# A change to a kernel

A Trainium2 kernel in raw Bass. Each change is traced through the code before it is run; then its result is given, and at the end why.

## The inputs

From the reference program:

~~~python
D_MODEL = 1024
BATCH = 1
SEQ = 512
DEPTH = 1
CHUNK = 64
EPS = 1e-6
ROPE_THETA = 10000.0
NEG_INF = -1e30
ATT_HEADS = 8
ATT_KV_HEADS = 2
ATT_HEAD_DIM = D_MODEL // ATT_HEADS
WINDOW = 128
WINDOW_CHUNKS = WINDOW // CHUNK
RET_HEADS = D_MODEL // 256
RET_QK_DIM = 256
RET_V_DIM = 512
PEER_HEADS = 8
N_KEYS = 128
N_EXPERTS = N_KEYS * N_KEYS
PEER_QUERY_DIM = 256
PEER_TOPK = 16
PEER_TOKEN_BLOCK = 128
PLE_DIM = 256
ATT_Q_W = ATT_HEADS * ATT_HEAD_DIM
ATT_KV_W = ATT_KV_HEADS * ATT_HEAD_DIM
RET_QK_W = RET_HEADS * RET_QK_DIM
RET_V_W = RET_HEADS * RET_V_DIM
IN_SPLITS = (ATT_Q_W, ATT_KV_W, ATT_KV_W, RET_QK_W, RET_QK_W, RET_V_W, RET_V_W, D_MODEL, D_MODEL)
IN_W = sum(IN_SPLITS)
kernel_name = "hybrid_swa_retention_peer_block"
_drawn_inputs = setup_inputs
def setup_inputs(seed: int = 0) -> dict:
    key = jax.random.key(seed)
    ks = jax.random.split(key, 20)
    f32 = jnp.float32
    nrm = lambda k, shape, scale: jax.random.normal(k, shape, f32) * scale
    gain = lambda k, shape: 1.0 + 0.02 * jax.random.normal(k, shape, f32)
    return {
        "x": nrm(ks[0], (BATCH, SEQ, D_MODEL), 1.0),
        "p": nrm(ks[1], (DEPTH, BATCH, SEQ, PLE_DIM), 1.0),
        "mix_norm": gain(ks[2], (DEPTH, D_MODEL)),
        "w_in": nrm(ks[3], (DEPTH, D_MODEL, IN_W), D_MODEL ** -0.5),
        "attn_sinks": nrm(ks[4], (DEPTH, ATT_HEADS), 1.0),
        "w_o_att": nrm(ks[5], (DEPTH, ATT_Q_W, D_MODEL), ATT_Q_W ** -0.5),
        "w_o_ret": nrm(ks[6], (DEPTH, RET_V_W, D_MODEL), RET_V_W ** -0.5),
        "w_out": nrm(ks[7], (DEPTH, D_MODEL, D_MODEL), D_MODEL ** -0.5),
        "ffn_norm": gain(ks[8], (DEPTH, D_MODEL)),
        "w_peer_query": nrm(ks[9], (DEPTH, D_MODEL, PEER_HEADS * PEER_QUERY_DIM), D_MODEL ** -0.5),
        "peer_sub_keys": nrm(ks[10], (DEPTH, 2, N_KEYS, PEER_QUERY_DIM // 2), (PEER_QUERY_DIM // 2) ** -0.5),
        "peer_down": nrm(ks[11], (DEPTH, N_EXPERTS, D_MODEL), D_MODEL ** -0.5),
        "peer_up": nrm(ks[12], (DEPTH, N_EXPERTS, D_MODEL), PEER_HEADS ** -0.5),
        "ple_norm": gain(ks[13], (DEPTH, D_MODEL)),
        "w_ple_gate": nrm(ks[14], (DEPTH, D_MODEL, D_MODEL), D_MODEL ** -0.5),
        "w_ple_proj": nrm(ks[15], (DEPTH, PLE_DIM, D_MODEL), PLE_DIM ** -0.5),
        "final_norm": gain(ks[16], (D_MODEL,)),
    }
def setup_inputs(seed=0):
    import zlib
    import numpy as np
    out = dict(_drawn_inputs(seed))
    spreads = {}
    factors = {'attn_sinks': 8.0, 'ple_norm': 38.508, 'final_norm': 8.173}
    for name, (base, spread) in spreads.items():
        noise = np.random.default_rng([zlib.crc32(name.encode()), seed]).standard_normal(out[name].shape)
        drawn = base * np.exp(spread * noise) if base else spread * noise
        out[name] = __import__('jax').numpy.asarray(drawn.astype(out[name].dtype))
    for name, factor in factors.items():
        out[name] = (out[name] * factor).astype(out[name].dtype)
    return out
~~~

## The kernel

This version passes the check below. Parts that the changes do not touch are left out, as marked.

~~~python
from contextlib import ExitStack
import numpy as np
import concourse.bass as bass
from concourse import mybir
F32 = mybir.dt.float32
F32R = mybir.dt.float32r
# ... lines 7 to 13 stand in the diff
PH, NKEY, TOPK = 8, 128, 16
PLE = 256
NEG = -1e30
P = 128
KT = D // P
TT = S // P
LOWEST = -3.0e38
AQ0, AK0, AV0 = 0, AH * ADH, AH * ADH + AKV * ADH
# ... lines 22 to 54 left out
UNIT = {k: n for n, k in enumerate(UNITS)}
DN0, UP0 = UNIT[("dn", 0)], UNIT[("up", 0)]
LEAD = 5
# ... lines 58 to 81 left out
for _k in OUT:
    if _k[0] in ("rv", "rg"):
        LAST_UNIT[_k] = UNIT[(_k[0], 4 * _k[1] + 3)]
    elif _k[0] == "wor":
        LAST_UNIT[_k] = UNIT[("wor", 4 * _k[1] + _k[2] // 2)]
    elif _k[0] == "av":
        LAST_UNIT[_k] = UNIT[("av", 1)]
    elif _k[0] == "pp":
# ... lines 90 to 93 left out
for _k, _n in OUT.items():
    if _k[0] in ("rv", "rg"):
        _units = range(LAST_UNIT[_k] - 3, LAST_UNIT[_k] + 1)
    elif _k[0] == "av":
        _units = range(LAST_UNIT[_k] - 1, LAST_UNIT[_k] + 1)
    else:
        _units = [LAST_UNIT[_k]]
# ... lines 101 to 144 stand in the diff
    return False, s if s < NMAIN else s - NX
def up_unit_of(n):
    return 15 * n // 16
FETCH_DOWN, FETCH_UP, ADD_UP_AT = {}, {}, {}
for _s, _u in enumerate(FETCH_AT):
    FETCH_DOWN.setdefault(DN0 + _u, []).append(_s)
for _n in range(NPAIR):
    FETCH_UP.setdefault(UP0 + LEAD + up_unit_of(_n), []).append(_n)
    ADD_UP_AT.setdefault(up_unit_of(_n) + AXPY_LAG, []).append(_n)
def block_program(nc, xT_d, w_d, small_d, rope_r_d, decay_d, rope_a_d, mask_d, pT_d, down_d, up_d, out_d):
    gate_d = nc.dram_tensor("gate_scratch", (NTG, P, NKEY * TG), F32, kind="Internal").ap()
    act_d = nc.dram_tensor("act_scratch", (NKEY // 2, P, 2 * TD), F32, kind="Internal").ap()
    x_d = nc.dram_tensor("x_scratch", (P, KT, S), F32, kind="Internal").ap()
    with ExitStack() as ctx:
        def sb(name, shape, dt=F32):
            return ctx.enter_context(nc.sbuf_tensor(name, shape, dt))
        def sem(name):
            return ctx.enter_context(nc.semaphore(name))
# ... lines 163 to 168 left out
        b_hi = sb("b_hi", [P, KT, S], F32R)
        b_lo = sb("b_lo", [P, KT, S], F32R)
        small = sb("small", [P, SMALL])
        ident, ones = small[:, 0:128], small[:, 128:256]
        iota = small[:, 256:384]
# ... lines 174 to 180 stand in the diff
        def cut(at, n):
            assert at + n <= SCRATCH, (at, n)
            return scr[:, at:at + n]
        def cut3(at, a, b):
            return cut(at, a * b).rearrange("p (a b) -> p a b", a=a)
        yacc = cut3(0, KT, S)
        tile2 = cut3(4096, 2, S)
        prod = cut(5120, S)
        sq = cut3(8704, 2, S)
        rrms = cut(10752, S)
        ssum = cut(11264, S)
        rms4, inv4 = misc[:, 104:108], misc[:, 108:112]
        rope_r = cut3(5632, 2, S)
        decay = cut3(6656, 2, S)
        r_q = cut3(7680, 2, S)
        r_k = cut3(8704, 2, S)
        r_v_hi, r_v_lo = b_hi[:, TT:, :], b_lo[:, TT:, :]
        r_prod = cut(9728, S)
        r_g = cut3(11776, TT, RDV)
        r_s_hi, r_s_lo = (b[:, 0:TT, :].rearrange("p a n -> p (a n)") for b in (b_hi, b_lo))
# ... lines 201 to 203 left out
        a_k = cut3(5632, AKV, S)
        a_v = cut3(6656, TT, AKV * ADH)
        a_q = cut3(7680, 2, S)
        a_s = cut(8704, 2048).rearrange("p (b t k) -> p b t k", b=2, t=TT)
        a_pT = cut(10752, 1024).rearrange("p (t b q) -> p t b q", t=TT, b=2)
        rope_a = cut3(13824, 2, S)
        mask = cut(12800, 1024).rearrange("p (t k) -> p t k", t=TT)
        k_swap, q_swap = cut3(9728, 2, S), cut3(11776, 2, S)
# ... lines 212 to 224 stand in the diff
        expert_of = cut(14592, NPAIR).bitcast(U32)
        dots, gate_sparse, act_sparse = cut(14720, NPAIR), cut(14848, NPAIR), cut(14976, NPAIR)
        u_ring = xT.rearrange("p k t -> p (k t)").rearrange("p (r n) -> p r n", r=U_SLOTS)
        v_ring = cut3(6912, V_SLOTS, D)
# ... lines 229 to 246 stand in the diff
        gates = [x[:, 0:JQ * TD].rearrange("p (g j t) -> p g j t", g=NTG, j=JQ) for x in halves]
        acts = [x[:, JQ * TD:2 * JQ * TD].rearrange("p (j t) -> p j t", j=JQ) for x in halves]
        wgt = cut3(16 * TD, 2, TD)
        pT = cut3(10240, 2, S)
        y_tok = cut3(0, TT, D)
        pproj = [cut(at, S) for at in (*range(5632, 8704, S), *range(9728, 10752, S))]
        final = cut3(0, KT, S)
        bank = ctx.enter_context(nc.psum_tensor("bank", [P, 8, 512], F32))
# ... lines 255 to 286 left out
        av_ready, sc_done, sc_read = sem("av_ready"), sem("sc_done"), sem("sc_read")
        max_ready, exp_ready, p_ready = sem("max_ready"), sem("exp_ready"), sem("p_ready")
        pt_done, pT_ready, pv_done = sem("pt_done"), sem("pT_ready"), sem("pv_done")
        qp_ready = sem("qp_ready")
# ... lines 291 to 297 stand in the diff
        ident_ready = sem("ident_ready")
        extra_ready, extra_dotted, extra_gelu = sem("extra_ready"), sem("extra_dotted"), sem("extra_gelu")
        filled, copies_ready = sem("filled"), sem("copies_ready")
        htok_done, expert_ready, dot_done = sem("htok_done"), sem("expert_ready"), sem("dot_done")
        u_landed = [sem(f"u_landed{i}") for i in range(U_SLOTS)]
        v_landed = [sem(f"v_landed{i}") for i in range(V_SLOTS)]
        keysT_ready, dots_gelu, act_sparse_ready = sem("keysT_ready"), sem("dots_gelu"), sem("act_sparse_ready")
# ... lines 305 to 308 left out
        gate_landed = [sem(f"gate_landed{i}") for i in range(3)]
# ... lines 310 to 315 left out
        dve_step = sem("dve_step")
        block = ctx.enter_context(nc.Block())
        w_rounds = w_d[0:NU // RAW * RAW].rearrange("(r s) p n -> s r p n", s=RAW)
        gate_quads = gate_d.rearrange("g p (i b n) -> b i p g n", b=2, n=JQ * TG)
        act_quads = act_d.rearrange("(i b a) p n -> b i p a n", b=2, a=2)
        gate_pairs = gate_d.rearrange("(i b) p n -> b i p n", b=2)
        act_pairs = act_d.rearrange("(i a) p n -> a i p n", a=STEP // 2)
# ... lines 323 to 331 stand in the diff
        YT_BANKS = (6, 7, 2, 3, 4, 5, 6, 7)
        def proj_bank(key):
            if key in ASIDE:
                return bank[:, 2 + key[1], :]
# ... lines 336 to 340 left out
        def wait_used(eng, u):
# ... lines 342 to 344 left out
            elif kind == "up":
# ... lines 346 to 351 left out
        def _(sp):
            sp.dma_start(raw[:, 0, :], w_d[0]).then_inc(landed[0], 16)
            sp.dma_start(small[:, :], small_d).then_inc(small_landed, 16)
# ... lines 355 to 370 left out
        def _(pool):
# ... lines 372 to 379 left out
            for u in range(first * RING, NU):
                pool.wait_ge(hi_done, u + 1)
                lower(u % RING).then_inc(lo_done, 1)
                for r in FETCH_DOWN.get(u, ()):
# ... lines 384 to 388 left out
                    if extra:
                        pool.wait_ge(extra_ready, 1)
                    elif n % TOPK == 0:
                        pool.wait_ge(expert_ready, n // TOPK + 1)
# ... lines 393 to 398 left out
                for n in FETCH_UP.get(u, ()):
                    if n == 0:
                        for b in range(2):
                            pool.wait_ge(gate_written[b], 16 * (NTG // 2))
# ... lines 403 to 409 left out
        def _(sc):
            ahead = [0]
            tiles = [0]
            def upper(u, u_mod):
# ... lines 414 to 417 left out
                nc.scalar.activation(w_hi[:, u_mod, :], raw[:, s, :], ACT.Copy).then_inc(hi_done, 1)
# ... lines 419 to 426 left out
            def to_tile(key, func):
                src = output(key)
# ... lines 429 to 436 left out
            def swap_halves(r, dst):
                z = tile2[:, (tiles[0] - 1) % 2, :]
                for half in range(2):
                    at = slice(64 * half, 64 * half + 64)
                    other = slice(64 - 64 * half, 128 - 64 * half)
                    sc.dma_start(dst[at, r % 2, :], z[other]).then_inc(swapped[r % 2], 16)
# ... lines 443 to 449 left out
            def gained_upper(r, k, dst):
                nc.scalar.activation(dst[:, k, :], xT[:, k, :], ACT.Copy,
                                     scale=gains[:, r, k:k + 1]).then_inc(u_hi_ready, 1)
# ... lines 453 to 455 left out
            def norm_upper(r, k):
                sc.wait_ge(normed_ready, KT * r + k + 1)
                nc.scalar.activation(h_hi[:, k, :], normed[:, k % 2, :], ACT.Copy).then_inc(h_hi_ready, 1)
# ... lines 459 to 475 left out
            def transposed_upper(i, cs):
                for c in cs:
                    sc.wait_ge(tr_done, 4 * i + c + 1)
                    nc.scalar.activation(b_hi[:, c, :], bank[:, 6 + c % 2, :], ACT.Copy).then_inc(b_hi_ready, 1)
            for i in range(RH):
# ... lines 481 to 488 left out
                for t in range(TT):
                    src = output(("rv", i, t))
                    if i > 0 and t == 0:
                        sc.wait_ge(y_done, TT * i)
                    nc.scalar.activation(r_v_hi[:, t, :], src, ACT.Copy).then_inc(rv_hi_ready, 1)
                    if i > 0 and t == 0:
                        transposed_upper(i - 1, (2, 3))
                for t in range(TT):
                    src = output(("rg", i, t))
                    nc.scalar.activation(r_g[:, t, :], src, ACT.Silu).then_inc(rg_ready, 1)
# ... lines 499 to 506 left out
            for t in range(TT):
                src = output(("av", t))
                nc.scalar.activation(a_v[:, t, :], src[:, 0:AKV * ADH], ACT.Copy).then_inc(av_ready, 1)
# ... lines 510 to 517 left out
            for i in range(AH + 4):
# ... lines 519 to 523 left out
                if 0 <= i - 2 < AH:
# ... lines 525 to 529 left out
                    nc.scalar.activation(esink, negmax, ACT.Exp, bias=sinks[:, h:h + 1]).then_inc(exp_ready, 1)
                if 0 <= i - 3 < AH:
# ... lines 532 to 535 left out
                    nc.scalar.activation(a_pT.rearrange("p t b q -> p (t b q)"),
                                         bank[:, 5:7, :].rearrange("p a b -> p (a b)"), ACT.Copy).then_inc(pT_ready, 1)
                if 0 <= i - 4 < AH:
# ... lines 539 to 542 left out
                    nc.scalar.activation(b_hi[:, h, :], bank[:, 7, :], ACT.Copy).then_inc(b_hi_ready, 1)
            nc.scalar.activation(ident_r[:, :], ident, ACT.Copy).then_inc(ident_ready, 1)
            for m in range(1, KT):
                to_tile(("ga", m), ACT.Sigmoid)
            for m in range(KT):
                sc.wait_ge(yacc_ready, RH * KT + m + 1)
                nc.scalar.activation(h_hi[:, m, :], merged(m), ACT.Copy).then_inc(h_hi_ready, 1)
# ... lines 550 to 556 left out
            def key_scores(m):
# ... lines 558 to 560 left out
                nc.scalar.activation(s12[:, m % 8].rearrange("p t k -> p (t k)"), bank[:, 2 + m % 2, :],
                                     ACT.Copy).then_inc(s12_ready, 1)
# ... lines 563 to 573 left out
            for m in range(RAW_Q, 2 * PH):
                src = output(("pq", m))
                sc.wait_ge(ks_done, m - 1)
                nc.scalar.activation(tile2[:, m % 2, :], src, ACT.Copy).then_inc(qp_ready, 1)
# ... lines 578 to 582 left out
            def gelu(i, c):
# ... lines 584 to 587 left out
                else:
                    sc.wait_ge(z_done, e - (RING - LEAD - 1))
                    upper(u, (DN0 + LEAD + c) % RING)
                sc.wait_ge(z_done, e + 1)
                if c % 2 == 0 and not (isinstance(i, int) and STEP * i + c < 4):
                    sc.wait_ge(act_written[c // 2 % 2], 32 * i + 16 * (c // 4))
                nc.scalar.activation(act[:, c % 4, 0:TZ], bank[:, c % 2, 0:TZ], ACT.Gelu_apprx_tanh).then_inc(act_ready, 1)
# ... lines 595 to 598 left out
            def stage_gates(j, q):
                b, t = q // (TG // 4), 4 * (q % (TG // 4))
                if t == 0 and not (isinstance(j, int) and j == 0):
                    sc.wait_ge(gate_written[b], 16 * j)
                sc.wait_ge(oh_used, 16 * j + (q + 1))
                nc.scalar.activation(stage[:, b, :, t:t + 4].rearrange("p j t -> p t j"), scattered(q),
                                     ACT.Copy).then_inc(stage_ready, 1)
            def store_gates(j, b):
                sc.wait_ge(stage_ready, 16 * j + 8 * (b + 1))
                sc.dma_start(gate_pairs[b][j], stage[:, b].rearrange("p j t -> p (j t)")).then_inc(gate_written[b], 16)
# ... lines 609 to 617 stand in the diff
            def gate_turn(j):
                for c in range(STEP):
                    stage_gates(j, 2 * c)
                    gelu(j + (FIRST_Z + 1), c)
                    stage_gates(j, 2 * c + 1)
                    if c == 1 and not (isinstance(j, int) and j == 0):
# ... lines 624 to 628 left out
            with sc.Fori(1, FIRST_Z) as i:
                gelu_turn(i)
            for c in range(STEP):
                if c < 2:
                    copies, h = ((copies_hi, h_hi), (copies_lo, h_lo))[c]
                    nc.scalar.activation(copies.rearrange("p k (g t) -> p k g t", t=NX),
                                         h[:, :, TZ:TD].unsqueeze(2).to_broadcast([P, KT, P // NX, NX]),
                                         ACT.Copy).then_inc(copies_ready, 1)
                if c == EXP_AT:
                    sc.wait_ge(top_ready, 1)
                    nc.scalar.activation(gate_s.rearrange("p t n -> p (t n)"), gate_s.rearrange("p t n -> p (t n)"),
                                         ACT.Exp).then_inc(gexp_ready, 1)
                if c == SELECT_AT:
# ... lines 642 to 654 stand in the diff
            sc.wait_ge(p_landed, 16)
            sc.wait_ge(oh_used, TD // 4)
            for k in range(2):
                nc.scalar.activation(b_hi[:, 6 + k, :], pT[:, k, :], ACT.Copy).then_inc(p_hi_ready, 1)
            def weight_upper(e, c):
                sc.wait_ge(wgt_ready, e + 1)
                if not isinstance(e, int) or e >= 4:
                    sc.wait_ge(up_done, e - 3)
                nc.scalar.activation(b_hi[:, c % 4, 0:TD], wgt[:, c % 2, :], ACT.Copy).then_inc(wgt_hi_ready, 1)
            def up_turn(i):
                last = i == NKEY // STEP - 1
                for c in range(STEP):
                    e = STEP * i + c
                    upper(UP0 + LEAD + e, (UP0 + LEAD + e) % RING)
                    if not last or c + AHEAD < STEP:
                        weight_upper(e + AHEAD, (c + AHEAD) % STEP)
                    if c % JQ == JQ - 1 and e // JQ + 3 < NKEY // JQ:
                        sc.wait_ge(wgt_ready, e + 1)
                        read_back(e // JQ + 3)
            for c in range(STEP):
                if c == STEP - 1:
# ... lines 676 to 684 stand in the diff
            nc.scalar.activation(dots, dots, ACT.Gelu_apprx_tanh).then_inc(dots_gelu, 1)
            read_back(2)
            for i in range(NKEY // STEP - 1):
                up_turn(i)
            sc.wait_ge(wgt_ready, NKEY - STEP)
            sc.dma_start(xT[:, :, :], x_d).then_inc(x_back, 16)
            up_turn(NKEY // STEP - 1)
            ahead[0] = UP0 + NKEY + LEAD
            def evict(t, b, at):
                nc.scalar.activation(y_tok[:, t, at], bank[:, b, :], ACT.Copy).then_inc(y_act_ready, 1)
            sc.wait_ge(wgt_ready, NKEY)
            sc.wait_ge(axpy_done, NPAIR)
            evict(TDT, 4, slice(0, 512))
            for t in range(TDT):
                if t < TDT - 1:
                    sc.wait_ge(up_tile_done, t + 1)
                else:
                    sc.wait_ge(up_done, NKEY)
                evict(t, UP_BANKS[t][0], slice(0, 512))
            def embed(m):
                src = output(("pp", m))
                nc.scalar.activation(pproj[m], src, ACT.Copy).then_inc(pproj_ready, 1)
# ... lines 707 to 735 left out
        def _(pe):
# ... lines 737 to 805 left out
            def retention_out(i):
                pe.wait_ge(b_ready, 4 * (i + 1))
                for m in range(KT):
                    columns(("wor", i, m), b_hi, b_lo, kt=4, u=UNIT[("wor", 4 * i + m // 2)],
                            at=P * (m % 2), width=2 * P)
# ... lines 811 to 933 left out
            key_scores(2 * PH - 1)
            def down(i, c, halfway=None):
                e = STEP * i + c
                pe.wait_ge(lo_done, e + (DN0 + 1))
                if isinstance(i, int) and i == 0 and c < 2:
# ... lines 939 to 942 left out
                for k in range(KT):
                    if k == KT // 2 and halfway is not None:
                        halfway()
                    ins = mm3(bank[:, c % 2, 0:TZ], w_hi[:, s, P * k:P * k + P], w_lo[:, s, P * k:P * k + P],
                              h_hi[:, k, 0:TZ], h_lo[:, k, 0:TZ], k == 0, k == KT - 1)
                ins.then_inc(z_done, 1)
            def down_turn(i):
                for c in range(STEP):
                    down(i, c)
            def scatter(j, q):
                pe.wait_ge(oh_ready, 16 * j + (q + 1))
# ... lines 954 to 962 stand in the diff
                for c in range(STEP):
                    down(j + (FIRST_Z + 1), c, halfway=lambda: scatter(j, 2 * c))
                    scatter(j, 2 * c + 1)
                    if isinstance(j, int) and (j, c) == REP_AT:
                        pe.wait_ge(dot_done, NMAIN)
                        pe.wait_ge(copies_ready, 2)
                        token_rows(lambda h, k: (copies_hi if h is h_hi else copies_lo)[:, k, :])
                    if isinstance(j, int) and (j, c) == TOK_AT:
                        pe.wait_ge(dot_done, NMAIN + NX)
                        token_rows(lambda h, k: h[:, k, TD:S])
            down_turn(0)
            with pe.Fori(1, FIRST_Z) as i:
                down_turn(i)
            for c in range(SELECT_AT):
                down(FIRST_Z, c)
            pe.wait_ge(s12_ready, 2 * PH)
            pe.wait_ge(sel_ready, 1)
            for t in range(TDT):
                for a in range(2):
                    nc.tensor.transpose(bank[:, 2 + a, P * t:P * t + P], sel_s[:, t, a, :], ident)
# ... lines 983 to 991 left out
            pe.wait_ge(stage_ready, TD // 4)
            def up(i, c):
# ... lines 994 to 997 left out
                last = isinstance(i, int) and i > 0 and c == STEP - 1
                s = (UP0 + c) % RING
                for t in range(TDT):
                    a = slice(P * t, P * t + P)
                    for n, b in enumerate(UP_BANKS[t]):
                        if first and b == 0:
                            pe.wait_ge(act_ready, NKEY)
# ... lines 1005 to 1035 left out
            last = UNIT[("pg", KT - 1)]
            pe.wait_ge(lo_done, last + 1)
# ... lines 1038 to 1046 left out
        def _(ve):
            steps = [0]
            tiles = [0]
            def step(ins):
                steps[0] += 1
                ins.then_inc(dve_step, 1)
                ve.wait_ge(dve_step, steps[0])
            counts = {}
            def mark(ins, signal):
                counts[signal.name] = counts.get(signal.name, 0) + 1
                ins.then_inc(signal, 1)
                ve.wait_ge(signal, counts[signal.name])
            tt, ts, stt = nc.vector.tensor_tensor, nc.vector.tensor_scalar, nc.vector.scalar_tensor_tensor
            done = [0]
            def dot():
# ... lines 1062 to 1064 left out
                if r in (0, NMAIN, NMAIN + NX):
                    ve.wait_ge(htok_done, 1 + (r >= NMAIN) + (r >= NMAIN + NX))
                ve.wait_ge(u_landed[r % U_SLOTS], 16 * (r // U_SLOTS + 1))
                row = u_ring[:, r % U_SLOTS, :]
# ... lines 1069 to 1077 stand in the diff
                    ins().then_inc(dve_step, 1)
                if more:
                    dot()
                ve.wait_ge(dve_step, steps[0])
            def gained_lower(r, k, lo, hi):
                ve.wait_ge(u_hi_ready, KT * r + k + 1)
                stt(out=lo[:, k, :], in0=xT[:, k, :], scalar=gains[:, r, k:k + 1], in1=hi[:, k, :].bitcast(F32),
                    op0=ALU.mult, op1=ALU.subtract).then_inc(u_ready, 1)
            def add_square(r, k):
                if k > 0:
# ... lines 1088 to 1091 left out
                    tt(ssum if k == KT - 1 else total, total, sq[:, k % 2, :], ALU.add).then_inc(sq_used, 1)
            def norm_scale(r):
                ve.wait_ge(ss_done, r + 1)
                mark(ts(rms4, bank[:, 7, 0:TT], 1.0 / D, EPS, ALU.mult, ALU.add), ms_ready)
# ... lines 1096 to 1177 left out
            for i in range(RH):
# ... lines 1179 to 1192 left out
                for j in range(TT):
                    ve.wait_ge(rs_done, TT * i + j + 1)
                    n = S - P * j
                    at = slice(S_AT[j], S_AT[j] + n)
# ... lines 1197 to 1279 left out
            def scaled_query(m):
# ... lines 1281 to 1284 left out
                mark(tt(tile2[:, m % 2, :], proj_bank(key), rrms, ALU.mult), qp_ready)
                ve.sem_inc(free_of(key), 1)
            norm_scale(1)
            nc.vector.memset(act[:, :, TZ:TD], 1.0).then_inc(filled, 1)
            scaled_query(0)
            step(nc.vector.tensor_copy(iota_p, iota))
            norm(1, {2: lambda: scaled_query(1), 6: lambda: scaled_query(2)})
            scaled_query(RAW_Q - 1)
            def best(lists, more=0):
                def each(f, dot_after):
                    together([lambda a=a: f(*a) for a in lists], dot_after)
                each(lambda src, rest, v, p: nc.vector.max(v[:, 0:8], src), more > 0)
                each(lambda src, rest, v, p: nc.vector.max_index(p[:, 0:8], v[:, 0:8], src), more > 1)
# ... lines 1298 to 1337 stand in the diff
                    dot()
            g4 = gate_s.rearrange("p t (h k) -> p (t h) k", h=PH)
            top3 = top.rearrange("p t h k -> p (t h) k")
            mark(tt(g4, top3, top3[:, :, 0:1].to_broadcast([P, TT * PH, TOPK]), ALU.subtract), top_ready)
            next_dots(DOTS_EXP)
            ve.wait_ge(gexp_ready, 1)
            step(nc.vector.tensor_reduce(gsum, g4, AX_X, ALU.add))
            step(nc.vector.reciprocal(gsum, gsum))
            mark(tt(g4, g4, gsum.unsqueeze(2).to_broadcast([P, TT * PH, TOPK]), ALU.mult), sel_ready)
# ... lines 1347 to 1391 stand in the diff
                ve.wait_ge(p_hi_ready, k + 1)
                mark(tt(b_lo[:, 4 + k, :], pT[:, k, :], b_hi[:, 6 + k, :].bitcast(F32), ALU.subtract), p_split)
            next_dots(NLAST)
            def axpy(n):
                ve.wait_ge(v_landed[n % V_SLOTS], 16 * (n // V_SLOTS + 1))
                a = act_sparse[:, n:n + 1]
                if n == 0:
                    ins = ts(y_sparse, v_slot(n), a, None, ALU.mult)
                else:
                    ve.wait_ge(axpy_done, n)
                    ins = stt(out=y_sparse, in0=v_slot(n), scalar=a, in1=y_sparse, op0=ALU.mult, op1=ALU.add)
                ins.then_inc(axpy_done, 1)
            def weigh(e):
                c = e % STEP
                if e >= 2:
# ... lines 1407 to 1413 stand in the diff
                   gates[r][:, :, c % JQ, :], ALU.mult).then_inc(wgt_ready, 1)
                if e == AXPY_LAG - 1:
                    ve.wait_ge(dots_gelu, 1)
                    mark(tt(act_sparse, dots, gate_sparse, ALU.mult), act_sparse_ready)
# ... lines 1418 to 1420 left out
                tt(b_lo[:, c % 4, 0:TD], wgt[:, c % 2, :], b_hi[:, c % 4, 0:TD].bitcast(F32),
                   ALU.subtract).then_inc(wgt_split, 1)
            for e in range(NKEY):
                weigh(e)
            def evict(t, b, at):
                nc.vector.tensor_copy(y_tok[:, t, at], bank[:, b, :]).then_inc(y_dve_ready, 1)
            ve.wait_ge(axpy_done, NPAIR)
            evict(TDT, 5, slice(512, 1024))
            for t in range(TDT):
                if t < TDT - 1:
                    ve.wait_ge(up_tile_done, t + 1)
                else:
                    ve.wait_ge(up_done, NKEY)
                evict(t, UP_BANKS[t][1], slice(512, 1024))
            ve.wait_ge(x_back, 16)
            for m in range(KT + 2):
                if m < KT:
                    ve.wait_ge(yT_done, m + 1)
                    tt(xT[:, m, :], bank[:, YT_BANKS[m], :], xT[:, m, :], ALU.add).then_inc(up_added, 1)
# ... lines 1440 to 1467 left out
            for k in range(KT):
                stt(out=final[:, k, :], in0=xT[:, k, :], scalar=gains[:, 3, k:k + 1], in1=bank[:, 7, :],
                    op0=ALU.mult, op1=ALU.mult).then_inc(final_ready, 1)
def constants():
# ... lines 1472 to 1491 left out
    fixed = np.concatenate([eye, np.ones((P, P), f),
                            np.broadcast_to(np.arange(P, dtype=f), (P, P))], 1)
    return rope_r, rope_a, decay, mask, fixed
def kernel(**inputs):
# ... lines 1496 to 1498 left out
    rope_r, rope_a, decay, mask, fixed = constants()
# ... lines 1500 to 1503 left out
    down = a["peer_down"][0].reshape(P, NKEY, KT, P).transpose(1, 3, 2, 0).reshape(NKEY, P, UW)
    up = a["peer_up"][0].reshape(P, NKEY, D).transpose(1, 0, 2)
    pp = a["w_ple_proj"][0].reshape(2, P, 2, 4 * P).transpose(2, 1, 0, 3).reshape(2, P, UW)
    kinds = {
        "aq": by_columns(w_in, AQ0, AH), "ak": by_columns(w_in, AK0, AKV), "av": by_columns(w_in, AV0, AKV),
# ... lines 1509 to 1512 left out
        "pq": by_columns(a["w_peer_query"][0], 0, 2 * PH), "dn": down, "up": up, "pp": pp,
        "pg": by_columns(a["w_ple_gate"][0], 0, KT),
    }
    weights = np.empty((NU, P, UW), np.float32)
    for n, (kind, i) in enumerate(UNITS):
        weights[n] = kinds[kind][i]
    def to_columns(x, tiles):
        return np.ascontiguousarray(x.reshape(S, tiles, P).transpose(2, 1, 0))
    gains = np.stack([a["mix_norm"][0], a["ffn_norm"][0], a["ple_norm"][0], a["final_norm"]])
# ... lines 1522 to 1529 stand in the diff
        "decay": decay, "rope_a": rope_a, "mask": mask, "p_cols": to_columns(a["p"][0, 0], 2),
        "peer_down": np.ascontiguousarray(a["peer_down"][0]), "peer_up": np.ascontiguousarray(a["peer_up"][0]),
    }
# ... lines 1533 to 1537 left out
~~~

## The check

Each version is built for the chip and then run in the instruction-level simulator with its race detector on. The run must end, and the outputs must be finite and agree with the reference within bounds. A version can fail by a data race, a semaphore race, a deadlock, NaN or inf, wrong values, a read of memory that it has not written, or a refusal by the build. The simulator fills memory that was never written with NaN and refuses most reads of bytes that still belong to an earlier tile.

## Change 1, to the kernel above

~~~diff
--- before.py
+++ after.py
@@ -7,7 +7,7 @@
 U32 = mybir.dt.uint32
 ALU = mybir.AluOpType
 ACT = mybir.ActivationFunctionType
-AX_X = mybir.AxisListType.X
+AX_X, AX_XY = mybir.AxisListType.X, mybir.AxisListType.XY
 D, S, CHUNK, EPS = 1024, 512, 64, 1e-6
 AH, AKV, ADH = 8, 2, 128
 RH, RDK, RDV = 4, 256, 512
@@ -101,44 +101,51 @@
     for _u in _units:
         USED_AT[_u] = _n
 S_AT = [sum(S - P * i for i in range(j)) for j in range(TT)]
-SMALL = 3 * P + 4 * KT + AH + 2 * NKEY + 32
+SMALL = 3 * P + 4 * KT + AH + 2 * NKEY
 SCRATCH = 15104
 HALVES = (slice(0, S // 2), slice(S // 2, S))
 TD = S - P
 TDT = TD // P
-NX = 16
+NX = 32
 TZ = TD - NX
 TG = 32
 NTG = TD // TG
 JQ = 4
 STEP = 8
 FIRST_Z = 8
-EXP_AT, SELECT_AT = 3, 6
+EXP_AT, SELECT_AT = 4, 6
 AHEAD = 2
 RAW_Q = 4
 NPAIR = PH * TOPK
+WIDE_ROWS, NARROW = 4, 4
+NWIDE = WIDE_ROWS * TOPK
+NCAND = NWIDE + (TOPK - WIDE_ROWS) * NARROW
 U_SLOTS = 4
 V_SLOTS = 6
 PLAIN_HEADS = 4
-DOTS_DECODE, DOTS_HEAD = 2, 13
-DOTS_EXP, DOTS_SELECT = 4, 4
+DOTS_DECODE, DOTS_HEAD = 2, 15
+DOTS_EXP, DOTS_SELECT = 5, 5
 DOTS_EARLY = (PH - 1) * DOTS_DECODE + (PH - PLAIN_HEADS) * DOTS_HEAD + DOTS_EXP + DOTS_SELECT
-ODD = tuple(range(1, TG // 2, 2))
-DOT_QUADS = ((2, 2, 2, 2, 2, 2, 7, 9, 11, 13, 15), ODD, (1, 3, 5, 11, 13, 15)) + 3 * (tuple(sorted(ODD + (4, 10))),)
-NMAIN = DOTS_EARLY + DOT_QUADS[0].count(2)
+DOT_QUADS = ((1, 3, 5, 8, 9, 11, 12, 14, 15),
+             (0, 1, 3, 4, 5, 7, 8, 9, 11, 12, 13, 15),
+             (0, 1, 3, 4, 5, 7, 8, 9, 11, 12, 13, 15),
+             (0, 1, 5, 6, 8, 9, 11, 12, 14, 15),
+             (1, 2, 4, 5, 7, 8, 10, 11, 13, 14, 15),
+             (1, 2, 4, 5, 7, 8, 10, 11, 13, 14, 15))
+NMAIN = DOTS_EARLY + 3
 NROWS = NPAIR + NX
-REP_AT, TOK_AT = (0, 1), (2, 4)
+REP_AT, TOK_AT, EXTRA_TURN = (0, 2), (3, 1), 5
 NGATE = sum(map(len, DOT_QUADS))
 NLAST = NROWS - DOTS_EARLY - NGATE
 AXPY_LAG = 8
-EARLY_FETCH = (8, 8, 9, 9, 11, 11, 14, 15, 15, 16, 16, 17, 18, 18, 21, 22, 22, 23, 24, 25, 26, 28, 29, 30, 31,
-               31, 32, 32, 33, 34, 34, 37, 37, 38, 38, 40, 42, 42, 44, 45, 47, 47, 48, 48, 49, 49, 51, 51, 53, 53,
-               54, 54, 55, 57, 57, 59, 59, 60, 60, 61, 62, 62, 63, 66, 66, 67, 68, 68, 70, 70, 72, 72, 73, 73)
-FETCH_AT = EARLY_FETCH + (74, 74, 75, 75, 76, 76)
-FETCH_AT += tuple(STEP * (FIRST_Z + 1 + j) + q // 2 + 3 for j in range(len(DOT_QUADS)) for q in DOT_QUADS[j])[6:]
-FETCH_AT += tuple(NKEY - STEP + 3 + 8 * i // NLAST for i in range(NLAST))
-assert len(EARLY_FETCH) == DOTS_EARLY and len(FETCH_AT) == NROWS
-assert all(x <= y for x, y in zip(FETCH_AT, FETCH_AT[1:])) and FETCH_AT[-1] < NKEY + LEAD
+FETCH_AT = (2, 2, 3, 3, 4, 5, 6, 7, 7, 8, 8, 9, 10, 10, 11, 11, 12, 13, 13, 14, 14, 17, 18, 20, 21,
+            22, 23, 23, 24, 24, 25, 26, 26, 27, 28, 28, 29, 30, 31, 32, 34, 35, 37, 38, 39, 40, 40, 41, 41, 42,
+            43, 44, 45, 45, 46, 47, 48, 48, 49, 52, 53, 54, 54, 55, 55, 56, 57, 58, 58, 59, 60, 60, 61, 62, 63,
+            63, 66, 67, 68, 68, 69, 69, 71, 73, 74, 74, 75, 75, 76, 77, 78, 79, 80, 80, 81, 82, 82, 83, 83, 84,
+            85, 85, 86, 87, 87, 88, 89, 89, 90, 91, 91, 92, 93, 93, 94, 95, 95, 96, 97, 97, 98, 99, 99, 102, 103,
+            103, 104, 105, 105, 106, 106, 107, 108, 109, 109, 110, 111, 112, 112, 113, 114, 114, 115, 116, 117, 117, 118, 119, 120, 120,
+            121, 122, 122, 123, 123, 124, 124, 125, 125, 125)
+assert len(FETCH_AT) == NROWS and all(x <= y for x, y in zip(FETCH_AT, FETCH_AT[1:])) and FETCH_AT[-1] < NKEY + LEAD
 def row_of(s):
     if NMAIN <= s < NMAIN + NX:
         return True, s - NMAIN
@@ -174,7 +181,6 @@
         gains = small[:, 384:416].rearrange("p (n k) -> p n k", n=4)
         sinks = small[:, 416:424]
         sub_keys = small[:, 424:680].rearrange("p (a k) -> p a k", a=2)
-        same_half = small[:, 680:712].rearrange("p (a k) -> p a k", a=2)
         misc = sb("misc", [P, 128])
         ident_r = sb("ident_r", [P, P], F32R)
         scr = sb("scr", [P, SCRATCH])
@@ -212,13 +218,13 @@
         smax, negmax, psum4, esink, rden = (misc[:, 48 + 4 * n:52 + 4 * n] for n in range(5))
         s12 = cut(5632, 4096).rearrange("p (m t k) -> p m t k", m=8, t=TT)
         taken = cut(1024, 1024).rearrange("p (t k) -> p t k", t=TT)
-        cand = cut(0, 1024).rearrange("p (t k) -> p t k", t=TT)
+        cand = cut(0, TT * NCAND).rearrange("p (t k) -> p t k", t=TT)
         val = cut(9728, 1024).rearrange("p (t m k) -> p t m k", t=TT, m=2 * PH)
         idx = cut(10752, 1024).bitcast(U32).rearrange("p (t m k) -> p t m k", t=TT, m=2 * PH)
         top = cut(2048, 512).rearrange("p (t h k) -> p t h k", t=TT, h=PH)
-        pos = cut(2560, 512).bitcast(U32).rearrange("p (t h k) -> p t h k", t=TT, h=PH)
-        posu = cut(3072, 128).bitcast(U32).rearrange("p (t a k) -> p t a k", t=TT, a=2)
-        posf = cut(3200, 128).rearrange("p (t a k) -> p t a k", t=TT, a=2)
+        pos = cut(2560, 512).bitcast(U32).rearrange("p (h t k) -> p h t k", t=TT, h=PH)
+        posu = cut(5120, 512).bitcast(U32)
+        posf = cut(3072, 512)
         pick = cut(0, 2048).rearrange("p (n j) -> p n j", j=TOPK)
         sel_s = cut(11776, 1024).rearrange("p (t a n) -> p t a n", t=TT, a=2)
         gate_s = cut(3584, 512).rearrange("p (t n) -> p t n", t=TT)
@@ -229,18 +235,18 @@
         def v_slot(n):
             return v_ring[:, n % V_SLOTS, :]
         gsum = misc[:, 72:104]
-        two_halves, turned = cut3(8192, 2, NX), cut3(8224, 2, NX)
         copies_hi, copies_lo = (b.rearrange("p a n -> p (a n)").rearrange("p (k n) -> p k n", n=P)
                                 for b in (b_hi[:, 4:6, :], b_lo[:, 6:8, :]))
-        expert_extra = cut(8256, NX).bitcast(U32)
-        ids_extra, dots_extra, act_extra = cut(8272, NX), cut(8288, NX), cut(8304, NX)
+        gates_s = cut(8320, TD)
+        expert_extra, ids_extra = cut(8192, NX).bitcast(U32), cut(8224, NX)
+        dots_extra, act_extra, turned = cut(8256, NX), cut(8288, NX), cut(12800, NX)
         stage = cut(0, 8192).rearrange("p (b j t) -> p b j t", b=2, t=TG)
         keysT = cut3(8704, 2, TD)
-        onehots = [b[:, 0:4, :].rearrange("p a n -> p (a n)").rearrange("p (b n q k) -> p b n q k", b=2, q=4, n=2)
-                   for b in (b_hi, b_lo)]
+        onehots = [b[:, 2 * n:2 * n + 2, :].rearrange("p a n -> p (a n)").rearrange("p (q x k) -> p q x k", q=2, k=P)
+                   for b in (b_hi, b_lo) for n in range(2)]
         gated = [cut3(at, 4, P) for at in (11264, 11776, 12288, 9600)]
-        def onehot(q, x, n):
-            return onehots[q // 2 % 2][:, q % 2, n, x, :]
+        def onehot(q, x):
+            return onehots[q // 2 % 2][:, q % 2, x, :]
         act = cut3(13056, 4, TD)
         spare = xT.rearrange("p k t -> p (k t)")[:, 0:8 * TD]
         halves = [cut(0, 8 * TD), cut(8 * TD, 8 * TD), spare]
@@ -291,7 +297,7 @@
         ks_done, s12_ready, s12_free = sem("ks_done"), sem("s12_ready"), sem("s12_free")
         top_ready, gexp_ready = sem("top_ready"), sem("gexp_ready")
         sel_ready, selT_done = sem("sel_ready"), sem("selT_done")
-        oh_compared, oh_ready, oh_used = sem("oh_compared"), sem("oh_ready"), sem("oh_used")
+        oh_ready, oh_used = sem("oh_ready"), sem("oh_used")
         stage_ready = sem("stage_ready")
         gate_written = [sem("gate_written0"), sem("gate_written1")]
         x_spilled, x_back = sem("x_spilled"), sem("x_back")
@@ -323,9 +329,10 @@
         def scattered(q):
             return bank[:, 2 + q % 2, :].rearrange("p (t j) -> p t j", t=4)
         keys_T = keysT.rearrange("p n (i b c) -> p n i b c", i=NTG // 2, b=2)
-        gates_T = bank[:, 6, 0:TD].rearrange("p (i b c) -> p i b c", i=NTG // 2, b=2)
+        gates_T = gates_s.rearrange("p (i b c) -> p i b c", i=NTG // 2, b=2)
         iota_p = bank[:, 6, TD:S]
-        idx_p = bank[:, 7, 0:P]
+        idx_p, ids_p = bank[:, 7, 0:P], bank[:, 7, P:P + TOPK]
+        row_col = bank[:, 7, 2 * P:S].rearrange("p (h t a k) -> p h t a k", h=2, t=TT, a=2)
         h_tok = bank[:, 4:6, :].rearrange("p b n -> p (b n)")
         y_sparse = bank[:, 4:6, :].rearrange("p b n -> p (b n)")
         UP_BANKS = ((6, 7), (2, 3), (0, 1))
@@ -609,9 +616,13 @@
             def gelu_turn(i):
                 for c in range(STEP):
                     gelu(i, c)
+            def gates_back(h, groups):
+                (i, b), r = divmod(h, 2), h % 3
+                sc.dma_start(gates[r][:, groups].rearrange("p g j t -> p g (j t)"), gate_quads[b][i][:, groups]
+                             ).then_inc(gate_landed[r], 16)
             def read_back(h):
                 (i, b), r = divmod(h, 2), h % 3
-                sc.dma_start(gates[r].rearrange("p g j t -> p g (j t)"), gate_quads[b][i]).then_inc(gate_landed[r], 16)
+                gates_back(h, slice(NTG - 1 if h < 2 else 0, NTG))
                 for par in range(2):
                     sc.wait_ge(act_written[par], 32 * i + 16 * (b + 1))
                 sc.dma_start(acts[r].rearrange("p (a j) t -> p a (j t)", a=2), act_quads[b][i]).then_inc(acts_landed[r], 16)
@@ -642,13 +653,14 @@
                     sc.wait_ge(selT_done, 1)
                     for n in range(2):
                         nc.scalar.activation(keysT[:, n, :], bank[:, 2 + n, 0:TD], ACT.Copy).then_inc(keysT_ready, 1)
+                    nc.scalar.activation(gates_s, bank[:, 6, 0:TD], ACT.Copy).then_inc(keysT_ready, 1)
                 gelu(FIRST_Z, c)
             gate_turn(0)
             sc.dma_start(pT[:, :, :], pT_d).then_inc(p_landed, 16)
             for j in range(1, TOK_AT[0] + 1):
                 gate_turn(j)
             sc.wait_ge(extra_dotted, 1)
-            nc.scalar.activation(act_extra, dots_extra, ACT.Gelu_apprx_tanh).then_inc(extra_gelu, 1)
+            nc.scalar.activation(act_extra, turned, ACT.Gelu_apprx_tanh).then_inc(extra_gelu, 1)
             with sc.Fori(TOK_AT[0] + 1, NTG // 2) as j:
                 gate_turn(j)
             store_gates(NTG // 2 - 1, 1)
@@ -676,9 +688,13 @@
                     for e in range(AHEAD):
                         weight_upper(e, e)
                 gelu(NKEY // STEP - 1, c)
-                if c == 2:
-                    for b in range(2):
-                        sc.wait_ge(gate_written[b], 16 * (NTG // 2))
+                if c == 0:
+                    sc.wait_ge(gate_written[0], 16 * (NTG // 2))
+                    sc.wait_ge(gate_written[1], 16 * (NTG // 2 - 1))
+                    for h in range(2):
+                        gates_back(h, slice(0, NTG - 1))
+                if c == 3:
+                    sc.wait_ge(gate_written[1], 16 * (NTG // 2))
                     read_back(0)
                     read_back(1)
             sc.wait_ge(dot_done, NROWS)
@@ -954,9 +970,9 @@
                 if not (isinstance(j, int) and 16 * j + q < 2):
                     pe.wait_ge(stage_ready, 16 * j + (q - 1))
                 else:
-                    pe.wait_ge(keysT_ready, 2)
+                    pe.wait_ge(keysT_ready, 3)
                 for x in range(4):
-                    ins = nc.tensor.matmul(scattered(q)[:, x, :], onehot(q, x, 0).bitcast(F32), gated[q % 4][:, x, :],
+                    ins = nc.tensor.matmul(scattered(q)[:, x, :], onehot(q, x).bitcast(F32), gated[q % 4][:, x, :],
                                            start=True, stop=True)
                 ins.then_inc(oh_used, 1)
             def scatter_turn(j):
@@ -1069,9 +1085,6 @@
                 to = dots_extra if extra else dots
                 stt(out=row, in0=row, scalar=1.0, in1=h_tok, op0=ALU.mult, op1=ALU.mult,
                     accum_out=to[:, n:n + 1]).then_inc(dot_done, 1)
-            def turn(src):
-                step(tt(two_halves, src.unsqueeze(1).to_broadcast([P, 2, NX]), same_half, ALU.mult))
-                step(nc.vector.transpose(turned.rearrange("p a k -> p (a k)"), two_halves.rearrange("p a k -> p (a k)")))
             def together(instructions, more=False):
                 for ins in instructions:
                     steps[0] += 1
@@ -1298,40 +1311,58 @@
                 each(lambda src, rest, v, p: nc.vector.match_replace(rest, v[:, 0:8], src, LOWEST), more > 2)
                 each(lambda src, rest, v, p: nc.vector.max(v[:, 8:16], rest), more > 3)
                 each(lambda src, rest, v, p: nc.vector.max_index(p[:, 8:16], v[:, 8:16], rest), more > 4)
+            def rows_and_columns(h, nh):
+                ps = pos[:, h:h + nh, :, :]
+                n = TT * nh * TOPK
+                u = [posu[:, n * c:n * c + n].rearrange("p (h t k) -> p h t k", t=TT, h=nh) for c in range(4)]
+                together([lambda: ts(u[0], ps, 4, None, ALU.logical_shift_right),
+                          lambda: ts(u[1], ps, 2, None, ALU.logical_shift_right),
+                          lambda: ts(u[2], ps, TOPK - 1, None, ALU.bitwise_and),
+                          lambda: ts(u[3], ps, NARROW - 1, None, ALU.bitwise_and)])
+                wide = posf[:, 0:n].rearrange("p (h t k) -> p h t k", t=TT, h=nh)
+                row, column = row_col[:, 0:nh, :, 0, :], row_col[:, 0:nh, :, 1, :]
+                step(stt(out=row, in0=u[1], scalar=float(WIDE_ROWS - NWIDE // NARROW), in1=u[0], op0=ALU.add, op1=ALU.max))
+                step(stt(out=wide, in0=row, scalar=float(WIDE_ROWS), in1=u[2], op0=ALU.is_lt, op1=ALU.mult))
+                step(tt(column, wide, u[3], ALU.max))
             def decode(h):
                 more = h > 0
                 at = slice(TOPK * h, TOPK * h + TOPK)
-                sel = sel_s[:, :, :, at]
-                together([lambda: ts(posu[:, :, 0, :], pos[:, :, h, :], 4, None, ALU.logical_shift_right),
-                          lambda: ts(posu[:, :, 1, :], pos[:, :, h, :], TOPK - 1, None, ALU.bitwise_and),
-                          lambda: nc.vector.tensor_copy(idx_p.rearrange("p (t a k) -> p t a k", t=TT, a=2),
-                                                        idx[:, :, 2 * h:2 * h + 2, :])])
-                step(nc.vector.tensor_copy(posf, posu))
-                together([lambda: tt(pick, posf.rearrange("p t a k -> p (t a k)").unsqueeze(2).to_broadcast([P, P, TOPK]),
-                                     iota_p[:, 0:TOPK].unsqueeze(1).to_broadcast([P, P, TOPK]), ALU.is_equal)], more)
+                sel = sel_s[:, 0:TDT, :, at]
+                idx4 = idx_p.rearrange("p (t a k) -> p t a k", t=TT, a=2)
+                step(nc.vector.tensor_copy(idx4, idx[:, :, 2 * h:2 * h + 2, :]))
+                step(ts(idx4[:, TDT, 0, :], idx[:, TDT, 2 * h, :], float(NKEY), None, ALU.mult))
+                rc = row_col[:, h % 2 if h < PH - 2 else 0].rearrange("p t a k -> p (t a k)")
+                together([lambda: tt(pick, rc.unsqueeze(2).to_broadcast([P, P, TOPK]),
+                                     iota[:, 0:TOPK].unsqueeze(1).to_broadcast([P, P, TOPK]), ALU.is_equal)], more)
                 p4 = pick.rearrange("p (n k) j -> p n k j", k=TOPK)
                 i4 = idx_p.rearrange("p (n j) -> p n j", j=TOPK).unsqueeze(2).to_broadcast([P, 2 * TT, TOPK, TOPK])
                 together([lambda: tt(p4, p4, i4, ALU.mult)], more)
-                step(nc.vector.tensor_reduce(sel.rearrange("p t a k -> p (t a) k"), p4, AX_X, ALU.add))
-                mark(stt(out=expert_of[:, at], in0=sel[:, TDT, 0, :], scalar=float(NKEY), in1=sel[:, TDT, 1, :],
-                         op0=ALU.mult, op1=ALU.add), expert_ready)
+                p3 = pick[:, 2 * TDT * TOPK:, :].rearrange("p (a k) j -> p k a j", a=2)
+                step(nc.vector.tensor_reduce(ids_p, p3, AX_XY, ALU.add))
+                mark(nc.vector.tensor_copy(expert_of[:, at], ids_p), expert_ready)
+                step(nc.vector.tensor_reduce(sel.rearrange("p t a k -> p (t a) k"), p4[:, 0:2 * TDT], AX_X, ALU.add))
             for m in range(2 * PH):
                 if m >= 2 * PLAIN_HEADS and m % 2 == 0:
-                    decode(m - 2 * PLAIN_HEADS)
-                    if m < 2 * PH - 2:
-                        decode(m - 2 * PLAIN_HEADS + 1)
+                    h, nh = m - 2 * PLAIN_HEADS, 2 if m < 2 * PH - 2 else 1
+                    rows_and_columns(h, nh)
+                    for d in range(nh):
+                        decode(h + d)
                 ve.wait_ge(s12_ready, m + 1)
                 best([(s12[:, m % 8, t, :], taken[:, t, 0:P], val[:, t, m, :], idx[:, t, m, :]) for t in range(TT)],
-                     4 if m >= 2 * PLAIN_HEADS else 0)
+                     5 if m >= 2 * PLAIN_HEADS else 0)
                 ve.sem_inc(s12_free, 1)
                 if m % 2 == 1:
                     h = m // 2
-                    together([lambda t=t: tt(cand[:, t, :].rearrange("p (a b) -> p a b", a=TOPK),
-                                             val[:, t, m - 1, :].unsqueeze(2).to_broadcast([P, TOPK, TOPK]),
-                                             val[:, t, m, :].unsqueeze(1).to_broadcast([P, TOPK, TOPK]), ALU.add)
-                              for t in range(TT)])
-                    best([(cand[:, t, :], taken[:, t, :], top[:, t, h, :], pos[:, t, h, :]) for t in range(TT)],
+                    together([lambda x=x: tt(x[0], val[:, :, m - 1, x[1]:x[2]].unsqueeze(3).to_broadcast([P, TT, x[2] - x[1], x[3]]),
+                                             val[:, :, m, 0:x[3]].unsqueeze(2).to_broadcast([P, TT, x[2] - x[1], x[3]]),
+                                             ALU.add)
+                              for x in ((cand[:, :, 0:NWIDE].rearrange("p t (a b) -> p t a b", a=WIDE_ROWS),
+                                         0, WIDE_ROWS, TOPK),
+                                        (cand[:, :, NWIDE:NCAND].rearrange("p t (a b) -> p t a b", b=NARROW),
+                                         WIDE_ROWS, TOPK, NARROW))])
+                    best([(cand[:, t, :], taken[:, t, 0:NCAND], top[:, t, h, :], pos[:, h, t, :]) for t in range(TT)],
                          5 if h >= PLAIN_HEADS else 0)
+            rows_and_columns(PH - 1, 1)
             decode(PH - 1)
             def next_dots(n):
                 for _ in range(n):
@@ -1347,45 +1378,36 @@
             step(nc.vector.tensor_copy(gate_sparse, gate_s[:, TDT, :]))
             next_dots(DOTS_SELECT)
             ve.wait_ge(selT_done, 1)
-            ve.wait_ge(keysT_ready, 2)
+            ve.wait_ge(keysT_ready, 3)
             step(stt(out=ids_extra, in0=keysT[:, 0, TZ:TD], scalar=float(NKEY), in1=keysT[:, 1, TZ:TD],
                      op0=ALU.mult, op1=ALU.add))
-            turn(ids_extra)
-            mark(tt(expert_extra, turned[:, 0, :], turned[:, 1, :], ALU.add), extra_ready)
+            step(nc.vector.transpose(turned, ids_extra))
+            mark(nc.vector.tensor_copy(expert_extra, turned), extra_ready)
             quads = TG // 4
-            def four_keys(j, q):
+            def one_hot(j, q):
+                if j > 0 or q >= 4:
+                    ve.wait_ge(oh_used, 16 * j + (q - 3))
                 c = 4 * (q % quads)
-                return keys_T[:, :, j, q // quads, c:c + 4].unsqueeze(3).to_broadcast([P, 2, 4, P])
-            def compare(j, q):
-                if not (isinstance(j, int) and 16 * j + q < 4):
-                    ve.wait_ge(oh_used, 16 * j + (q - 3))
-                tt(onehot(q, slice(0, 4), slice(0, 2)), iota_p.unsqueeze(1).unsqueeze(1).to_broadcast([P, 2, 4, P]),
-                   four_keys(j, q), ALU.is_equal).then_inc(oh_compared, 1)
-            def times_gate(j, q):
-                ve.wait_ge(oh_compared, 16 * j + (q + 1))
-                c = 4 * (q % quads)
-                gate = gates_T[:, j, q // quads, c:c + 4].unsqueeze(2).to_broadcast([P, 4, P])
-                tt(gated[q % 4], onehot(q, slice(0, 4), 1).bitcast(F32), gate, ALU.mult).then_inc(oh_ready, 1)
+                keys = keys_T[:, :, j, q // quads, c:c + 4]
+                tt(onehot(q, slice(0, 4)), iota_p.unsqueeze(1).to_broadcast([P, 4, P]),
+                   keys[:, 0, :].unsqueeze(2).to_broadcast([P, 4, P]), ALU.is_equal)
+                for x in range(4):
+                    ins = ts(gated[q % 4][:, x, :], iota_p, keys[:, 1, x:x + 1],
+                             gates_T[:, j, q // quads, c + x:c + x + 1], ALU.is_equal, ALU.mult)
+                ins.then_inc(oh_ready, 1)
             def one_hots(j):
-                last = j == NTG // 2 - 1
                 for q in range(2 * quads):
-                    if q + 1 < 2 * quads:
-                        compare(j, q + 1)
-                    elif not last:
-                        compare(j + 1, 0)
-                    times_gate(j, q)
+                    one_hot(j, q)
                     next_dots(DOT_QUADS[j].count(q))
                     if done[0] == NMAIN + NX and not extras[0]:
                         extras[0] = 1
                         ve.wait_ge(dot_done, NMAIN + NX)
-                        turn(dots_extra)
-                        mark(tt(dots_extra, turned[:, 0, :], turned[:, 1, :], ALU.add), extra_dotted)
+                        mark(nc.vector.transpose(turned, dots_extra), extra_dotted)
             extras = [0]
-            compare(0, 0)
             for j in range(NTG // 2):
-                if j == NTG // 2 - 2:
+                if j == EXTRA_TURN:
                     ve.wait_ge(extra_gelu, 1)
-                    step(tt(bank[:, 6, TZ:TD], bank[:, 6, TZ:TD], act_extra, ALU.mult))
+                    step(tt(gates_s[:, TZ:TD], gates_s[:, TZ:TD], act_extra, ALU.mult))
                 one_hots(j)
             ve.wait_ge(oh_used, TD // 4)
             for k in range(2):
@@ -1407,7 +1429,7 @@
                     ve.wait_ge(wgt_split, e - 1)
                 h, r = e // JQ, e // JQ % 3
                 if c % JQ == 0:
-                    ve.wait_ge(gate_landed[r], 16 * (h // 3 + 1))
+                    ve.wait_ge(gate_landed[r], 16 * (h // 3 + (2 if r < 2 else 1)))
                     ve.wait_ge(acts_landed[r], 16 * (h // 3 + 1))
                 tt(wgt[:, c % 2, :].rearrange("p (g t) -> p g t", g=NTG),
                    acts[r][:, c % JQ, :].rearrange("p (g t) -> p g t", g=NTG),
@@ -1522,8 +1544,7 @@
     gains = gains.reshape(4, KT, P).transpose(2, 0, 1).reshape(P, 4 * KT)
     sinks = np.broadcast_to(a["attn_sinks"][0], (P, AH))
     sub_keys = a["peer_sub_keys"][0].transpose(2, 0, 1).reshape(P, 2 * NKEY)
-    p, n = np.arange(P)[:, None] // NX % 2, np.arange(2 * NX)[None, :] // NX
-    small = np.ascontiguousarray(np.concatenate([fixed, gains, sinks, sub_keys, (p == n).astype(np.float32)], 1))
+    small = np.ascontiguousarray(np.concatenate([fixed, gains, sinks, sub_keys], 1))
     nc = bacc.Bacc("TRN2", target_bir_lowering=False, num_devices=1, dynamic_dma_scratch_size=1024)
     arrays = {
         "x_cols": to_columns(a["x"][0], KT), "weights": weights, "small_in": small, "rope_r": rope_r,
~~~

### Trace

1. Hunks in order.
 - Constants: AX_XY added; SMALL loses 32 columns; NX 16 to 32, so TZ = 352 and TD = 384; EXP_AT 4; NCAND = 64 + 12*4 = 112; new dot quotas; new FETCH_AT; REP_AT, TOK_AT and EXTRA_TURN.
 - Buffers: `same_half` removed; cand, pos, posu and posf relaid; `gates_s`, the extras, `turned` and `onehots` moved.
 - Semaphore `oh_compared` removed.
 - Bank 7 gains `ids_p` and `row_col`; `gates_T` moves to SBUF.
 - ScalarE: `gates_back` split out, a third keysT_ready increment, gelu from `turned`, read-back begun at c == 0.
 - PE: keysT_ready 3 and the new `onehot` signature.
 - VectorE: `rows_and_columns`, `decode`, narrow candidates, `one_hot` with fused compare and gate, a single transpose for the extras.
 - gate_landed thresholds; the host's `small` array.

2. Candidate decoding. Wide positions 0..63 have row pos>>4 and column pos&15. Narrow ones have row (pos>>2)-12 and column pos&3. The code forms row = max((pos>>2)+4-16, pos>>4). For 48: max(0,3)=3. For 63: max(3,3)=3. For 64: max(4,4)=4. For 111: max(15,6)=15. Column = max((row<4)*(pos&15), pos&3), right on both sides. Can a top-16 pair fall outside? Row a>=4 needs (a+1)(b+1)<=16, so b<=2, and four columns hold it.

3. Space there. posu's four parts of 128 fill 5120..5632, up to s12. posf's 128 words start at 3072, below gate_s at 3584. cand is 448 words, below taken at 1024. `row_col` is 2*4*2*16 = 256 words, columns 256..512 of bank 7, and `ids_p` is 128..144. The compare reads rc from PSUM and iota from SBUF, so there is one PSUM tensor input, as the Trainium skill's PSUM page requires. The stt on `row` also has one.

4. `decode`. Heads 0..5 come in pairs at m = 8, 10, 12, using h%2; head 6 at m = 14 and head 7 at the end use slot 0, matching `h < PH - 2 else 0`. idx_p for t = 3, a = 0 is scaled by 128 after its copy, each under `step`. p3 covers pick rows 96..127 as (a=2, k=16); the XY sum gives 128*i1+i2, an exact integer in fp32. The first read of each name follows its write and wait.

5. Counts. Per head 5+5+5 = 15 dots over four heads is 60, plus 7*2 = 14, plus 5+5, gives 84. The quotas are 9+12+12+10+11+11 = 65, so NLAST = 11. FETCH_AT has six runs of 25 and one of 10: 160 = NROWS.

6. Can the early fetches deadlock? Row 0 is fetched at DN0+2 and waits for expert_ready 1, from decode(0) at m = 8. ScalarE needs only eight s12_free for all sixteen key scores, so VectorE reaches m = 8. Before top_ready, 74 dots are needed; entry 73 is 62, while ScalarE before its EXP_AT wait has raised units to DN0+5+67 = DN0+72. The select dots reach entry 83 = 73, against DN0+74 before the selT_done wait. Entry 87 = 75 waits extra_ready, which needs keysT copied before the c = 6 gelu. No cycle appears. The raw-slot waits are left out.

7. PE's REP_AT (0,2) waits dot_done 87. VectorE makes dots 84, 85, 86 after q = 1, 3, 5, and q = 5 needs only oh_used 2. TOK_AT (3,1) waits 119; 84+9+12+12 = 117, and q = 0, 1 of turn 3 give 119. Both close.

8. Extras. `turned[32g+t, c] = ids_extra[32g+c, t]`, and the copies repeat the 32 tokens four times, so partition 32g+t holds token t. The transpose back restores slot by token. `gates_s[:, TZ:TD]` is group 11, turn 5 b 1, updated before one_hots(5). The extras fill 8192..8320, gates_s 8320..8704, keysT starts at 8704; `turned` is at 12800..12832, between gated and act at 13056. Sound.

9. `one_hot`. The compare and four fused ts write the one-hot and gated slots; only the last increments oh_ready. VectorE's queue is strict FIFO by the skill's PSUM page. Whether a last-only increment covers the earlier writes is a smaller doubt. Slots recur every four q, and the wait `16 * j + (q - 3)` covers q-4. Pointer scalars are both fp32 in SBUF. b_hi 0:4 is used, apart from copies at b_hi 4:6 and b_lo 6:8.

10. gate_landed. r 0 and 1 receive two DMAs for h<2: 32 awaited, then 48 for h = 3, 4. r = 2 has one per h. The counts agree.

11. Read-back at c == 0. It waits `gate_written[0], 16 * (NTG // 2)` = 96 and `gate_written[1], 16 * (NTG // 2 - 1)` = 80. The sixth b = 1 store, `store_gates(NTG // 2 - 1, 1)`, may be in flight. DRAM: groups 0..10 omit group 11, which that store writes, so DRAM is safe. What of the SBUF destination? stage is b 0 at 0..4096 and b 1 at 4096..8192. halves[1] starts at 8*384 = 3072, so gates[1] is 3072..4608. `gates_back(1, slice(0, 11))` writes 11*128 = 1408 words: 3072..4480. Words 4096..4480 belong to stage b = 1, whole of which the sixth store reads.

12. Does anything else order them? Between the store and c == 0 the printed ScalarE lines wait on p_landed, oh_used and, in gelu, z_done and act_written; none is raised by that store. Both are issued by ScalarE, but the skill's DMA page says DMAs on one queue are not ordered and only the completion semaphore orders them. The old code waited 96 on both at c == 2; the new wait of 96 on gate_written[1] stands at c == 3, after the write was issued. For h = 0 the target 0..1408 lies in stage b 0, covered by 96. So the h = 1 DMA writes bytes that an outstanding DMA reads.

13. Weighing. The selection arithmetic, counts and extras hold. The fault met is the unordered overlap at words 4096..4480 between the last gate store's read and the early read-back's write. It exists on every schedule as missing order, though values may survive when the store is quick. The forecast is a data race reported by the detector; the last-only oh_ready increment ranks below.

Verdict before the run: it fails with a data race (chance of passing: 7 in 100).

### Result

The version passed the check. It also gave the right result on a Trainium2 chip.

## Why change 1 passed

A near version failed with a data race:

~~~text
RaceCondition: Single-core race (core 0)
WRITE(bank) without proper synchronization with prior op WRITE(bank) which is DVE instruction #724, but this WRITE is only synchronized with DVE instructions through #723.
Prior Instruction I-13808 : DVE TensorCopy wait:S[dve_step]>=504 out=[dt.float32@bank_set+3584:[[4096, 128], [1, 128]]] in=[dt.uint32@scr_set+10752:[[15104, 128], [256, 4], [1, 32]]]  update:S[dve_step]++1
[cut]
~~~

From that version to this one:

~~~diff
--- before.py
+++ after.py
@@ -1330,6 +1330,6 @@
                 sel = sel_s[:, 0:TDT, :, at]
                 idx4 = idx_p.rearrange("p (t a k) -> p t a k", t=TT, a=2)
-                together([lambda: nc.vector.tensor_copy(idx4, idx[:, :, 2 * h:2 * h + 2, :]),
-                          lambda: ts(idx4[:, TDT, 0, :], idx[:, TDT, 2 * h, :], float(NKEY), None, ALU.mult)])
+                step(nc.vector.tensor_copy(idx4, idx[:, :, 2 * h:2 * h + 2, :]))
+                step(ts(idx4[:, TDT, 0, :], idx[:, TDT, 2 * h, :], float(NKEY), None, ALU.mult))
                 rc = row_col[:, h % 2 if h < PH - 2 else 0].rearrange("p t a k -> p (t a k)")
                 together([lambda: tt(pick, rc.unsqueeze(2).to_broadcast([P, P, TOPK]),
~~~

The copy writes all of `idx4` in bank 7, and the `ts` then rewrites its part `idx4[:, TDT, 0, :]`. These are two VectorE writes to the same bytes. In this version each stands in `step(...)`, which ends with `ve.wait_ge(dve_step, steps[0])`, so the copy has completed before the second is issued.

The near version put both in `together`, which waits only after the last. Its message names the earlier write: a TensorCopy to `bank_set+3584`, the start of bank 7, from `scr_set+10752`, the start of `idx` (head 0). The later write is synchronized only through #723, and the copy is #724. The message prints no later instruction; the `ts` is the likely one, since it is the only line paired with the copy. The rule comes from the message: VectorE issue order alone does not order two overlapping writes.

The other risk is the early read-back. `gates_back(1, slice(0, NTG - 1))` writes words 3072..4480, while the last `store_gates` reads stage b 1 from 4096. Both are ScalarE-queue DMAs over 128 partitions. The DMA page says that descriptors of one engine's queue start in order, and that when a later one completes the earlier has finished reading. That likely orders this write after the read, on the checker and the chip. Both runs came out clean; the exact DMA timing was not run.

The trace in hindsight. Step 12 went wrong. It took "DMAs on one queue are not ordered" as covering every pair. The page's warning concerns a DMA that reads what an earlier one writes; here the earlier DMA reads stage and the later one writes it, and the page gives an ordering for finished reads. The overlap 4096..4480 in step 11 is right. Step 12 should have asked which direction the hazard runs and whether both use the same queue and engines: `stage[:, b]` and `gates[r]` both span all partitions, and both calls are `sc.dma_start`. Step 13 then called the fault present on every schedule, which does not follow.

Step 4 did see the `idx4` writes "each under `step`", but did not mark the overlap of the scaled row with the copy as the delicate place. Step 9 left the last-only `oh_ready` increment as a doubt; the passing version has that pattern, and its checker run raised nothing. VectorE's strict FIFO queue is the likely reason.

To carry over. When a changed wait lets a DMA write bytes that an earlier DMA on the same queue still reads, separate write-after-read from read-after-write before calling a race. When two VectorE instructions write overlapping bytes, look for a completion wait between them.
